# A change to a kernel

A Trainium2 kernel in raw Bass. Each change is traced through the code before it is run; then its result is given, and at the end why.

## The inputs

From the reference program:

~~~python
D_MODEL = 1024
BATCH = 1
SEQ = 512
DEPTH = 2
GRID_W = 64
CTX_LEN = 256
N_MIXERS = 4
MIX_CONV = 0
MIX_POOL = 1
MIX_MLA = 2
MIX_CHUNK = 3
BRANCH = D_MODEL
EPS = 1e-6
CONV_WIDTH = 31
POOL_WINDOWS = (2, 4, 8, 16)
POOL_GROUP = BRANCH // len(POOL_WINDOWS)
MLA_HEADS = D_MODEL // 128
MLA_NOPE = 128
MLA_ROPE = 64
MLA_V = 128
MLA_Q_RANK = 3 * D_MODEL // 8
MLA_KV_RANK = D_MODEL // 4
MLA_KVC = MLA_KV_RANK + MLA_ROPE
MLA_SCALE = (MLA_NOPE + MLA_ROPE) ** -0.5
ROPE_THETA = 10000.0
Q_BLOCK = 128
CHUNK = 128
CHUNK_GROUPS = 8
CHUNK_GC = BRANCH // CHUNK_GROUPS
N_MIXERS_2 = 2
FOURIER_GROUPS = 4
FOURIER_GROUP_DIM = D_MODEL // FOURIER_GROUPS
RET_HEADS = 4
RET_QK_DIM = D_MODEL // RET_HEADS
RET_V_DIM = 2 * RET_QK_DIM
RET_CHUNK = 128
ROPE_BASE = 10000.0
D_FF = -(-8 * D_MODEL // (3 * 256)) * 256
_drawn_inputs = setup_inputs
def setup_inputs(seed=0):
    out = dict(first_inputs(seed))
    for name, value in second_inputs(seed + 1).items():
        if name != "x":
            out[name + "_2"] = value
    return out
def setup_inputs(seed=0):
    import zlib
    import numpy as np
    out = dict(_drawn_inputs(seed))
    spreads = {}
    factors = {'norm_g': 3.66,
     'b_mod': 6.531,
     'cv_db': 8.0,
     'cv_ln_g': 8.0,
     'cv_ln_b': 24.666,
     'pl_scale': 6.11,
     'b_ada_2': 3.622,
     'norm_mix_g_2': 56.96,
     'norm_ffn_g_2': 7.585,
     'final_norm_g_2': 7.746,
     'b_ada_final_2': 4.284}
    for name, (base, spread) in spreads.items():
        noise = np.random.default_rng([zlib.crc32(name.encode()), seed]).standard_normal(out[name].shape)
        drawn = base * np.exp(spread * noise) if base else spread * noise
        out[name] = jnp.asarray(drawn.astype(out[name].dtype))
    for name, factor in factors.items():
        out[name] = (out[name] * factor).astype(out[name].dtype)
    return out
~~~

## The kernel

This version passes the check below. Parts that the changes do not touch are left out, as marked.

~~~python
from contextlib import ExitStack
import numpy as np
import concourse.bass as bass
from concourse import mybir
F32 = mybir.dt.float32
F32R = mybir.dt.float32r
ALU = mybir.AluOpType
ACT = mybir.ActivationFunctionType
P = 128
T = 512
D = 1024
DC = D // P
EPS = 1e-6
TAPS = 31
HALO = TAPS // 2
ROW = T + 2 * HALO
WINDOWS = (2, 4, 8, 16)
PAD = WINDOWS[-1] // 2
GROUPS = 4
GD = D // GROUPS
HEADS = 4
DK = D // HEADS
DV = 2 * DK
FF = -(-8 * D // (3 * 256)) * 256
FC = FF // P
PARTS = (8, 8, FC - 16)
SLOTS = 4
UNIT = 1024
MOD_COLS = 20 * DC
MOD_GROUPS = MOD_COLS // 4
MOD_1 = 12
V_C = 0
V_BIAS = V_C + 2 * DC
V_GAIN = V_BIAS + MOD_COLS
V_DW = V_GAIN + 7 * DC
V_DB = V_DW + TAPS * DC
V_LNG = V_DB + DC
V_LNB = V_LNG + DC
V_POOL = V_LNB + DC
V_COLS = V_POOL + DC
DVE_CHUNKS = ((0,), (2, 3), (4, 5), (6, 7))
PE_TAPS = 16
ACT_TAPS = 13
BUSY = {"std": 1, "norm": 2, "conv": 6, "squares": 3, "layer norm": 4, "first norm": 4}
SHIFT = [3 * DC * n for n in range(7)]
G_START = 4
FIRST_PLACES = 10
BY_VECTOR = 2
def due(j, first):
    upto = lambda j: 0 if j < first else min(j + 1, 2 * (j - first + 1))
    return range(upto(j - 1), upto(j))
def sums_before(m):
    return max(m - 1, 1)
def starts(parts):
    at, found = 0, {}
    for name, n in parts:
        found[name] = at
        at += n
    return found, at
def head_order(of):
    out = []
    for h in range(HEADS):
        out += [of("qk", h), of("v", h), of("sc", h)]
        if 0 < h < HEADS - 1:
            out.append(of("ro", h - 1))
        out += [of("g", h), of("av", h)]
    return out + [of("ro", HEADS - 2), of("ro", HEADS - 1)]
def both_ffn(layer, n_in, n_out):
    return [x for p, n in enumerate(PARTS)
            for x in ((f"in{layer}{p}", n_in(n)), (f"out{layer}{p}", n_out))]
# ... lines 71 to 81 left out
UH, RH = U0["qk2"] - U0["qk1"], R0["qk2"] - R0["qk1"]
# ... lines 83 to 87 left out
ZH = Z0["q2"] - Z0["q1"]
SH = {n: i + 1 for i, n in enumerate((2,))}
RB = {n: i + 2 for i, n in enumerate(n for n in SH if n != 2)}
# ... lines 91 to 94 left out
ZRH = ZR0["q2"] - ZR0["q1"]
STATS = ["n0", "cv", "n1", "n2", "n3", "n4"] + [f"h{h}" for h in range(HEADS)] + ["n5", "n6"]
ST = {name: i for i, name in enumerate(STATS)}
AHEAD = ('n2',)
# ... lines 99 to 102 left out
SPREAD = {s: i for i, s in enumerate(s for s in STATS if s != "n2")}
H0 = {n: DC * i for i, n in enumerate((0, 1, 3, 4, 5, 6))}
TW = T // 2 + 2
TAPS_FIRST = TAPS + 1 + 4 * TAPS
TAPS_LEFT = TAPS_FIRST + 2 * (TAPS - PE_TAPS)
def build_program(nc, t):
    with ExitStack() as ctx:
        sem = lambda name: ctx.enter_context(nc.semaphore(name))
        sb = lambda name, shape, dt=F32: ctx.enter_context(nc.sbuf_tensor(name, shape, dt))
# ... lines 112 to 118 left out
        sq = sb("sq", [P, T])
        ssum = sb("ssum", [P, T])
        diag = sb("diag", [P, T])
        rb = sb("rb", [P, T])
        ident = sb("ident", [P, P])
        ones = sb("ones", [P, P])
        vec = sb("vec", [P, V_COLS])
        c_1 = sb("c_1", [P, DC])
        c_2 = sb("c_2", [P, DC])
        mraw = sb("mraw", [P, MOD_COLS])
        mtmp = sb("mtmp", [P, SLOTS])
        mod = sb("mod", [P, MOD_COLS])
        aff = sb("aff", [P, DC])
# ... lines 132 to 139 left out
        def phase(*parts, above=8 * T):
            with ExitStack() as s:
                if above:
                    s.enter_context(nc.sbuf_tensor(f"above_{parts[0][0]}", [P, above], F32))
                return [s.enter_context(nc.sbuf_tensor(n, shape, dt)) for n, shape, dt in parts]
# ... lines 145 to 173 left out
        ps = lambda name: ctx.enter_context(nc.psum_tensor(name, [P, T], F32))
# ... lines 175 to 177 left out
        c_all = ctx.enter_context(nc.psum_tensor("c_all", [P, 2 * T], F32))
# ... lines 179 to 181 left out
        x_in = [sem(f"x_in{b}") for b in range(4)]
        vec_in, cnt_in, fr_in, rot_in, mask_in, y_out = (
            sem(n) for n in ("vec_in", "cnt_in", "fr_in", "rot_in", "mask_in", "y_out"))
        hi_done = sem("hi_done")
        lo_done = sem("lo_done")
        unit_used = sem("unit_used")
        tile_done = sem("tile_done")
        left = [sem(f"left_bank{b}") for b in range(SLOTS)]
        zeroed, const_ready, c_ready = sem("zeroed"), sem("const_ready"), sem("c_ready")
        msum_step, msum_copied = sem("msum_step"), sem("msum_copied")
        c_diag_ready, c_all_done = sem("c_diag_ready"), sem("c_all_done")
        first_sum, first_mod, x_sum = sem("first_sum"), sem("first_mod"), sem("x_sum")
        rb_ready, xr_ready = sem("rb_ready"), sem("xr_ready")
        mod_step = sem("mod_step")
        sq_ready, sum_step, sq_used = sem("sq_ready"), sem("sum_step"), sem("sq_used")
        pair_sum = sem("pair_sum")
        pool_tap = sem("pool_tap")
        dg_in, pe_taps = sem("dg_in"), sem("pe_taps")
        product_ready = sem("product_ready")
        v_done = sem("v_done")
        stat_done, std_ready, rstd_ready, bc_done, mean_done, centered, scaled = (
            sem(n) for n in ("stat_done", "std_ready", "rstd_ready", "bc_done", "mean_done", "centered", "scaled"))
        m_ready, hh_ready, hl_ready = sem("m_ready"), sem("hh_ready"), sem("hl_ready")
        z_ready, zh_ready, zl_ready = sem("z_ready"), sem("zh_ready"), sem("zl_ready")
        halo_ready, y_ready, tap_done, ln_silu = sem("halo_ready"), sem("y_ready"), sem("tap_done"), sem("ln_silu")
# ... lines 207 to 212 left out
        def wait_unit(eng, name, n, i=0, per=SLOTS):
            eng.wait_ge(unit_used, per * i + (U0[name] + n + 1))
        def wait_left(eng, name, n, i=0, per=SLOTS):
            eng.wait_ge(left[n % SLOTS], (per // SLOTS) * i + ((R0[name] + n) // SLOTS + 1))
        def at(buf, i):
            return buf[:, i, :] if isinstance(i, int) else buf[:, bass.ds(i, 1), :].rearrange("p a n -> p (a n)")
        block = ctx.enter_context(nc.Block())
        @block.sync
        def _(sp):
            def four(name, a, first, width=UNIT, i=0, per_u=SLOTS, per_a=SLOTS, fresh=False):
                for s in range(SLOTS):
                    if not fresh:
                        sp.wait_ge(lo_done, per_u * i + (U0[name] + s + 1 - SLOTS))
                    src = a[bass.ds(per_a * i + (first + s), 1)].rearrange("a p n -> p (a n)")
                    sp.dma_start(w_raw[:, s, 0:width], src).then_inc(raw_in[s], 16)
            def later(name, n):
                U0[f"{name}+{n}"] = U0[name] + SLOTS * n
                return f"{name}+{n}"
            def mods(g, i=0, per=1):
                for s in range(SLOTS):
                    if isinstance(g, int) and g == G_START:
                        sp.wait_ge(first_sum, FIRST_PLACES + s + 1)
                    else:
                        sp.wait_ge(msum_step, SLOTS * per * i + (SLOTS * (g - 1 - G_START) + s + 1))
                    src = t["w_mods"][bass.ds(SLOTS * per * i + (SLOTS * g + s), 1)].rearrange("a p n -> p (a n)")
                    sp.dma_start(mods_ring[:, s, :], src).then_inc(mods_in[s], 16)
            def first_blocks(a, b):
                for n in range(a, b):
                    if n >= FIRST_PLACES:
                        sp.wait_ge(first_sum, n - FIRST_PLACES + 1)
                    sp.dma_start(first_place(n), t["w_mods"][n]).then_inc(first_in[n % FIRST_PLACES], 16)
            sp.dma_start(vec[:], t["vectors"]).then_inc(vec_in, 16)
            for b in range(4):
                sp.dma_start(x[:, 2 * b:2 * b + 2, :], t["x_t"][:, 2 * b:2 * b + 2, :]).then_inc(x_in[b], 16)
            first_blocks(0, 2 * BY_VECTOR)
            four("cv_ab", t["cv_ab"], 0, fresh=True)
            first_blocks(2 * BY_VECTOR, 2 * DC)
            mods(4)
            with sp.Fori(1, 4) as i:
                four("cv_ab", t["cv_ab"], 0, i=i)
            sp.dma_start(cv_dg[:], t["cv_dg"]).then_inc(dg_in, 16)
            mods(5)
            for b in range(2):
                four(later("cv_g", b), t["cv_g"], SLOTS * b)
            four(later("cv_out", 0), t["cv_out"], 0)
            mods(6)
            four(later("cv_out", 1), t["cv_out"], SLOTS)
            mods(7)
            mods(8)
            mods(9)
            four(later("pl_v", 0), t["pl_v"], 0)
            sp.wait_ge(zl_ready, Z0["cv"] + DC)
            sp.dma_start(pl_cnt[:], t["pl_cnt"]).then_inc(cnt_in, 16)
            sp.dma_start(fr_raw, t["dft_feature"]).then_inc(fr_in, 16)
            four(later("pl_v", 1), t["pl_v"], SLOTS)
            mods(10)
# ... lines 269 to 309 left out
            def mask_load(h):
                sp.dma_start(mask[:], t["decay"][bass.ds(h, 1)].rearrange("a p n -> p (a n)")).then_inc(mask_in, 16)
            sp.wait_ge(zl_ready, Z0["f02"] + PARTS[2])
            sp.dma_start(rot[:], t["rotary"]).then_inc(rot_in, 16)
            mask_load(0)
            four("qk0", t["ret"], 0)
            four("v0", t["ret"], 4)
            four("g0", t["ret"], 8)
            four("qk1", t["ret"], 16)
            sp.wait_ge(zl_ready, Z0["p0"] + 4)
            mask_load(1)
            four("v1", t["ret"], 20)
            with sp.Fori(0, HEADS - 2) as h:
                four("ro0", t["ret"], 12, i=h, per_u=UH, per_a=16)
                four("g1", t["ret"], 24, i=h, per_u=UH, per_a=16)
                four("qk2", t["ret"], 32, i=h, per_u=UH, per_a=16)
                sp.wait_ge(zl_ready, ZH * h + (Z0["p1"] + 4))
                mask_load(h + 2)
                four("v2", t["ret"], 36, i=h, per_u=UH, per_a=16)
# ... lines 329 to 332 left out
            for c in range(DC):
                sp.wait_ge(out_ready, c + 1)
                sp.dma_start(t["y_t"][:, c, :], x[:, c, :]).then_inc(y_out, 16)
            sp.wait_ge(y_out, 16 * DC)
        @block.gpsimd
        def _(pool):
# ... lines 339 to 347 left out
            def lo_part(u, s):
                pool.wait_ge(hi_done, u + 1)
                pool.tensor_tensor(w_lo[:, s, :], w_raw[:, s, :], w_hi[:, s, :].bitcast(F32),
                                   ALU.subtract).then_inc(lo_done, 1)
# ... lines 352 to 374 left out
            def tap(k):
                product = (sq, diag)[(k - 1) % 2]
                if k < ACT_TAPS:
                    pool.wait_ge(pool_tap, k)
                    pool.tensor_scalar(product[:], cv_y[:, ROW + k:ROW + k + T],
                                       vec[:, V_DW + DC * k + 1:V_DW + DC * k + 2], None,
                                       ALU.mult).then_inc(product_ready, 1)
                pool.wait_ge(product_ready, k)
                if k >= ACT_TAPS:
                    pool.wait_ge(pool_tap, k)
                pool.tensor_tensor(cv_acc[:, 1, :], cv_acc[:, 1, :], product[:], ALU.add).then_inc(pool_tap, 1)
            y_and_lo_parts(0, 0)
            pool.wait_ge(y_ready, 2)
            pool.tensor_scalar(cv_acc[:, 1, :], cv_y[:, ROW:ROW + T], vec[:, V_DW + 1:V_DW + 2],
                               vec[:, V_DB + 1:V_DB + 2], ALU.mult, ALU.add).then_inc(pool_tap, 1)
            for i in range(1, 4):
                y_and_lo_parts(i, 4 * i - 3)
# ... lines 392 to 412 left out
        def _(act):
            def refill(name, s, i=0, per=SLOTS):
                u = U0[name] + s + SLOTS
                if u >= N_UNITS:
                    return
                act.wait_ge(raw_in[u % SLOTS], 16 * (per // SLOTS) * i + 16 * (u // SLOTS + 1))
                act.wait_ge(unit_used, per * i + (u + 1 - SLOTS))
                act.activation(w_hi[:, u % SLOTS, :], w_raw[:, u % SLOTS, :], ACT.Copy).then_inc(hi_done, 1)
            def square(stat, c, src, i=0, per=0):
                if SS0[stat] + c:
                    act.wait_ge(sum_step, per * i + (SS0[stat] + c))
                if c == 0 and ST[stat]:
                    act.wait_ge(stat_done, i + ST[stat])
                act.activation(sq[:], src, ACT.Square).then_inc(sq_ready, 1)
            def load_table(function):
                act.activation(spare[:], eps[:], function)
            def std(stat, n):
                act.wait_ge(stat_done, stat + 1)
                act.wait_ge(const_ready, 1)
                act.activation(stdev[:], ps_stat[:, 0:4], ACT.Sqrt, bias=eps[:], scale=1.0 / n).then_inc(std_ready, 1)
            def norm(n):
                for c in range(DC):
                    act.wait_ge(m_ready, H0[n] + c + 1)
                    act.activation(h_hi[:, c, :], m_buf[:, c % 2, :], ACT.Identity,
                                   bias=mod[:, SHIFT[n] + c:SHIFT[n] + c + 1]).then_inc(hh_ready, 1)
            def hi(dst, q):
                act.activation(dst, z_buf[:, q, :], ACT.Copy).then_inc(zh_ready, 1)
            def shift_hi(n, scale):
                act.activation(sh[:, :, 0], mod[:, SHIFT[n]:SHIFT[n] + DC], ACT.Copy, scale=scale).then_inc(sh_hi, 1)
            def scaled_hi(dst, n, chunks):
                for c in chunks:
                    act.wait_ge(aff_ready, n)
                    act.activation(dst[:, c, :], x[:, c, :], ACT.Copy, scale=aff[:, c:c + 1]).then_inc(xa_hi, 1)
            def out(name, stat, ahead=None, first=0, shift=None):
                for j in range(DC):
# ... lines 448 to 456 left out
                        scaled_hi(ahead, int(stat[1]), due(j, first))
                    if name != "pl_out" or j < SLOTS:
                        refill(name, j)
            act.wait_ge(const_ready, 1)
            act.wait_ge(vec_in, 16)
            act.activation(c_2[:], vec[:, V_C + DC:V_C + 2 * DC], ACT.Silu)
            act.activation(c_1[:], vec[:, V_C:V_C + DC], ACT.Silu).then_inc(c_ready, 1)
            load_table(ACT.Sqrt)
            for c in range(DC):
                if c % 2 == 0:
                    act.wait_ge(x_in[c // 2], 16)
                if c >= 2:
                    act.wait_ge(x_sum, max(c - 2, 1))
                act.activation((sq, rb)[c % 2][:], x[:, c, :], ACT.Square).then_inc(sq_ready, 1)
            std(ST["n0"], D)
            def first_hi(u):
                act.wait_ge(raw_in[u], 16)
                act.activation(w_hi[:, u, :], w_raw[:, u, :], ACT.Copy).then_inc(hi_done, 1)
            def first_h(c):
                bias = mod[:, c:c + 1]
                if c < BY_VECTOR:
                    act.wait_ge(m_ready, c + 1)
                    act.activation(h_hi[:, c, :], m_buf[:, c % 2, :], ACT.Identity, bias=bias).then_inc(hh_ready, 1)
                    return
                m = (ps_stat, ps_bc)[c % 2]
                act.wait_ge(xr_ready, c - BY_VECTOR + 1)
                act.wait_ge(first_mod, 2 * c + 2)
                act.wait_ge(hl_ready, max(c - 1, 1))
                act.activation(m[:], cv_g[:, c, :], ACT.Identity, bias=bias, scale=aff[:, c:c + 1]).then_inc(m_ready, 1)
                act.wait_ge(m_ready, c + 1)
                act.activation(h_hi[:, c, :], m[:], ACT.Copy).then_inc(hh_ready, 1)
            first_hi(0)
            first_hi(1)
            act.wait_ge(bc_done, 1)
            act.wait_ge(x_sum, DC - 1)
            act.activation(rb[:], ps_bc[:], ACT.Copy).then_inc(rb_ready, 1)
            first_h(0)
            first_hi(2)
            first_h(1)
            first_hi(3)
            for c in range(BY_VECTOR, DC):
                first_h(c)
            def ab(i):
                for q in range(2):
                    wait_unit(act, "cv_ab", 2 * q, i)
                    if not isinstance(i, int):
                        act.wait_ge(y_ready, 2 * i + (q - 1))
                    act.activation(cv_g[:, 2 * q, :], bank[2 * q][:], ACT.Copy).then_inc(left[2 * q], 1)
                    refill("cv_ab", 2 * q, i)
                    wait_unit(act, "cv_ab", 2 * q + 1, i)
                    act.activation(cv_g[:, 2 * q + 1, :], bank[2 * q + 1][:], ACT.Sigmoid).then_inc(left[2 * q + 1], 1)
                    refill("cv_ab", 2 * q + 1, i)
            ab(0)
# ... lines 510 to 512 left out
            def products(k, n):
                for m in range(k, k + n):
                    act.wait_ge(pool_tap, sums_before(m))
                    if m == ACT_TAPS:
                        act.wait_ge(product_ready, ACT_TAPS - 1)
                    act.activation((sq, diag)[(m - 1) % 2][:], cv_y[:, ROW + m:ROW + m + T], ACT.Copy,
                                   scale=vec[:, V_DW + DC * m + 1:V_DW + DC * m + 2]).then_inc(product_ready, 1)
            def gate_tile(j):
                wait_unit(act, "cv_g", j)
                act.activation(cv_g[:, j, :], bank[j % SLOTS][:], ACT.Silu).then_inc(left[j % SLOTS], 1)
                refill("cv_g", j)
# ... lines 524 to 531 left out
            for c in range(DC):
                act.wait_ge(centered, c + 1)
                if c >= 2:
                    act.wait_ge(pair_sum, c // 2)
                act.activation((sq, ssum)[c % 2][:], cv_acc[:, c, :], ACT.Square).then_inc(sq_ready, 1)
            std(ST["cv"], D)
            load_table(ACT.Silu)
            gate_tile(SLOTS)
            gate_tile(SLOTS + 1)
            for c in range(DC + 1):
                if c in (2, 5):
                    gate_tile(SLOTS + 2 + c // 3)
                if c < DC:
                    act.wait_ge(scaled, c + 1)
                    act.activation(cv_acc[:, c, :], cv_acc[:, c, :], ACT.Silu, bias=vec[:, V_LNB + c:V_LNB + c + 1],
                                   scale=vec[:, V_LNG + c:V_LNG + c + 1]).then_inc(ln_silu, 1)
                if c:
                    act.wait_ge(z_ready, ZR0["cv"] + c)
# ... lines 550 to 582 left out
            for n in range(8):
                act.wait_ge(tile_done, n + 1)
                act.activation(ab_hi[:, n % 4, (n // 4) * T:(n // 4 + 1) * T], fr_bank[n][:], ACT.Copy,
                               scale=rstd[:, n % 4:n % 4 + 1]).then_inc(ab_ready, 1)
            for k in range(GROUPS):
                act.wait_ge(tile_done, 8 + 3 * k + 1)
# ... lines 589 to 646 left out
            def gate_silu(name, s, h=0):
                wait_unit(act, name, s, h, UH)
                act.activation(sg[:, s, :], bank[s][:], ACT.Silu).then_inc(left[s], 1)
                refill(name, s, h, UH)
            def copy_result(h, n):
                for j in range(4):
                    act.wait_ge(tile_done, 8 * h + (TD_HEAD + 8 * n + 4 + j + 1))
                    act.activation(yh[:, j, :], bank[j][:], ACT.Copy).then_inc(left[j], 1)
            def head_squares(h, n):
                for j in range(4):
                    act.wait_ge(centered, 4 * h + (DC + 4 * n + j + 1))
                    square(f"h{n}", j, yh[:, j, :], h, SS0["h1"] - SS0["h0"])
# ... lines 659 to 719 left out
        def _(v):
            steps = {"mod": 0}
            def add_bias(a, n):
                v.wait_ge(msum_copied, -(-(a + n) // 4) - G_START)
                v.tensor_tensor(mod[:, a:a + n], mraw[:, a:a + n], vec[:, V_BIAS + a:V_BIAS + a + n],
                                ALU.add).then_inc(mod_step, 1)
                steps["mod"] += 1
            def prepare(n):
                add_bias(SHIFT[n], 2 * DC)
                v.wait_ge(mod_step, steps["mod"])
                v.scalar_tensor_tensor(aff[:], mod[:, SHIFT[n] + DC:SHIFT[n] + 2 * DC], 1.0,
                                       vec[:, V_GAIN + n * DC:V_GAIN + (n + 1) * DC], ALU.add,
                                       ALU.mult).then_inc(aff_ready, 1)
            def gate(n, j):
                c = SHIFT[n] + 2 * DC + j
                return mod[:, c:c + 1]
            def add_square(stat, c, i=0, per=0, per_sq=0):
                v.wait_ge(sq_ready, per_sq * i + (SQ0[stat] + c + 1))
                if SS0[stat] + c:
                    v.wait_ge(sum_step, per * i + (SS0[stat] + c))
                so_far = ps_stat if stat in AHEAD else ssum
                if c == 0:
                    v.tensor_copy(so_far[:], sq[:]).then_inc(sum_step, 1)
                else:
                    v.tensor_tensor((so_far if c < DC - 1 else ssum)[:], so_far[:], sq[:],
                                    ALU.add).then_inc(sum_step, 1)
            def shift_lo(n, scale):
                v.wait_ge(aff_ready, n)
                v.wait_ge(sh_hi, SH[n])
                v.scalar_tensor_tensor(sh[:, :, 1], mod[:, SHIFT[n]:SHIFT[n] + DC], scale, sh[:, :, 0].bitcast(F32),
                                       ALU.mult, ALU.subtract).then_inc(sh_lo, 1)
            def scaled_lo(dst_hi, dst_lo, stat, chunks):
                for c in chunks:
                    v.wait_ge(xa_hi, XA0[stat] + c + 1)
                    v.scalar_tensor_tensor(dst_lo[:, c, :], x[:, c, :], aff[:, c:c + 1], dst_hi[:, c, :].bitcast(F32),
                                           ALU.mult, ALU.subtract).then_inc(xa_lo, 1)
            def inverse(stat):
                v.wait_ge(std_ready, stat + 1)
                v.reciprocal(rstd[:], stdev[:]).then_inc(rstd_ready, 1)
            def norm(n, stat, lo=True):
                if STATS[stat] not in AHEAD:
                    prepare(n)
# ... lines 762 to 776 left out
            def sum_mods(g, i=0):
                sum_blocks(g, range(SLOTS), i)
                end_mods(g, i)
            def sum_blocks(g, blocks, i=0):
                if g > G_START:
                    v.wait_ge(msum_copied, i + (g - G_START))
                for s in blocks:
                    v.wait_ge(mods_in[s], 16 * i + 16 * (g - G_START + 1))
                    v.tensor_tensor_reduce(out=mods_ring[:, s, :], in0=mods_ring[:, s, :], in1=c_all[:], scale=1.0,
                                           scalar=0.0, op0=ALU.mult, op1=ALU.add,
                                           accum_out=mtmp[:, s:s + 1]).then_inc(msum_step, 1)
            def end_mods(g, i=0):
                v.wait_ge(msum_step, SLOTS * i + SLOTS * (g - G_START + 1))
                dst = mraw[:, 4 * g:4 * g + 4] if isinstance(i, int) else mraw[:, bass.ds(4 * i + 4 * g, 4)]
                v.tensor_copy(dst, mtmp[:]).then_inc(msum_copied, 1)
            def c_diagonal(column):
                for k in range(DC):
                    v.tensor_scalar(c_diag[:, k * P:(k + 1) * P], ident[:], column(k), None,
                                    ALU.mult).then_inc(c_diag_ready, 1)
            def z_free(z, i=0, per=0):
                if not isinstance(i, int) or per * i + z >= 2:
                    v.wait_ge(zl_ready, per * i + (z - 1))
            def lo(dst, hi, z, q, i=0, per=0):
                v.wait_ge(zh_ready, per * i + (z + 1))
                v.tensor_tensor(dst, z_buf[:, q, :], hi, ALU.subtract).then_inc(zl_ready, 1)
            def out(name, n, stat, per_unit=1, g=None, upto=2, ahead=None, first=0, shift=None):
                for j in range(DC):
# ... lines 804 to 808 left out
                    v.scalar_tensor_tensor(x[:, j, :], bank[j % SLOTS][:], gate(n, j), x[:, j, :],
                                           ALU.mult, ALU.add).then_inc(left[j % SLOTS], 1)
                    if stat is not None and j < (DC if ahead else DC - 1):
                        add_square(stat, j)
                    if ahead is not None:
                        if j == first and shift:
                            shift_lo(int(stat[1]), shift)
                        scaled_lo(*ahead, stat, due(j, first))
            def first_sums(c):
                for n in (2 * c, 2 * c + 1):
                    col = DC * (n % 2) + n // 2
                    v.wait_ge(first_in[n % FIRST_PLACES], 16 * (n // FIRST_PLACES + 1))
                    v.tensor_tensor_reduce(out=first_place(n), in0=first_place(n), in1=c_all[:], scale=1.0, scalar=0.0,
                                           op0=ALU.mult, op1=ALU.add,
                                           accum_out=mraw[:, col:col + 1]).then_inc(first_sum, 1)
            def first_mods(c):
                two = lambda b, a: b[:, a + c:a + c + DC + 1:DC]
                v.wait_ge(first_sum, 2 * c + 2)
                v.tensor_tensor(two(mod, 0), two(mraw, 0), two(vec, V_BIAS), ALU.add).then_inc(first_mod, 1)
                v.wait_ge(first_mod, 2 * c + 1)
                v.scalar_tensor_tensor(aff[:, c:c + 1], mod[:, DC + c:DC + c + 1], 1.0,
                                       vec[:, V_GAIN + c:V_GAIN + c + 1], ALU.add, ALU.mult).then_inc(first_mod, 1)
            def first_m(c):
                v.wait_ge(first_mod, 2 * c + 2)
                v.scalar_tensor_tensor(m_buf[:, c % 2, :], x[:, c, :], aff[:, c:c + 1], ps_bc[:],
                                       ALU.mult, ALU.mult).then_inc(m_ready, 1)
            def first_lo(c):
                v.wait_ge(hh_ready, c + 1)
                h = h_hi[:, c, :].bitcast(F32)
                if c < BY_VECTOR:
                    v.scalar_tensor_tensor(h_lo[:, c, :], m_buf[:, c % 2, :], mod[:, c:c + 1], h, ALU.add,
                                           ALU.subtract).then_inc(hl_ready, 1)
                else:
                    v.tensor_tensor(h_lo[:, c, :], (ps_stat, ps_bc)[c % 2][:], h, ALU.subtract).then_inc(hl_ready, 1)
            v.wait_ge(const_ready, 1)
            v.wait_ge(c_ready, 1)
            c_diagonal(lambda k: c_1[:, k:k + 1])
            for c in range(1, DC):
                v.wait_ge(sq_ready, c + 1)
                if c == 1:
                    v.tensor_tensor(ssum[:], sq[:], rb[:], ALU.add).then_inc(x_sum, 1)
                else:
                    v.wait_ge(x_sum, c - 1)
                    v.tensor_tensor(ssum[:], ssum[:], (sq, rb)[c % 2][:], ALU.add).then_inc(x_sum, 1)
            v.wait_ge(vec_in, 16)
            v.wait_ge(c_all_done, 1)
            first_sums(0)
            first_mods(0)
            inverse(ST["n0"])
            v.wait_ge(rb_ready, 1)
            first_m(0)
            first_sums(1)
            first_mods(1)
            first_lo(0)
            first_m(1)
            for c in range(BY_VECTOR, DC):
                first_sums(c)
                first_mods(c)
                first_lo(c - 1)
            first_lo(DC - 1)
            sum_mods(G_START)
            acc = (ps_bc, ps_stat)
            def first_tap(q, c, k, bias=True):
                y, weight = cv_y[:, c * ROW + k:c * ROW + k + T], vec[:, V_DW + DC * k + c:V_DW + DC * k + c + 1]
                if bias:
                    v.tensor_scalar(acc[q][:], y, weight, vec[:, V_DB + c:V_DB + c + 1], ALU.mult,
                                    ALU.add).then_inc(tap_done, 1)
                else:
                    v.tensor_scalar(acc[q][:], y, weight, None, ALU.mult).then_inc(tap_done, 1)
            def later_tap(q, c, k, out=None):
                if isinstance(k, int):
                    y, weight = cv_y[:, c * ROW + k:c * ROW + k + T], vec[:, V_DW + DC * k + c:V_DW + DC * k + c + 1]
                else:
                    y, weight = cv_y[:, bass.ds(k + c * ROW, T)], vec[:, bass.ds(DC * k + (V_DW + c), 1)]
                v.scalar_tensor_tensor(acc[q][:] if out is None else out, y, weight, acc[q][:], ALU.mult,
                                       ALU.add).then_inc(tap_done, 1)
            v.wait_ge(y_ready, 1)
            first_tap(0, 0, 0)
# ... lines 887 to 894 left out
            v.wait_ge(tap_done, TAPS)
            v.tensor_tensor(cv_acc[:, 0, :], acc[0][:], cv_acc[:, 0, :], ALU.add).then_inc(tap_done, 1)
            done = TAPS + 1
            for chunks in DVE_CHUNKS[1:]:
# ... lines 899 to 914 left out
            for q, c in enumerate(DVE_CHUNKS[-1]):
                v.wait_ge(tap_done, done + q - 1)
                v.tensor_tensor(cv_acc[:, c, :], bank[q][:], cv_acc[:, c, :], ALU.add).then_inc(tap_done, 1)
            sum_mods(5)
            add_bias(SHIFT[0] + 2 * DC, DC)
            v.wait_ge(mean_done, 1)
            for c in range(DC + 1):
                if c < DC:
                    v.scalar_tensor_tensor(cv_acc[:, c, :], bank[2][:], -1.0 / D, cv_acc[:, c, :],
                                           ALU.mult, ALU.add).then_inc(centered, 1)
                if c >= 2 and c % 2 == 0:
                    v.wait_ge(sq_ready, SQ0["cv"] + c)
                    if c > 2:
                        v.wait_ge(sq_used, c // 2 - 1)
                    v.tensor_tensor(diag[:], sq[:], ssum[:], ALU.add).then_inc(pair_sum, 1)
            sum_blocks(6, (0, 1))
            inverse(ST["cv"])
            sum_blocks(6, (2,))
            v.wait_ge(bc_done, SPREAD["cv"] + 1)
            for c in range(DC + 2):
# ... lines 935 to 941 left out
                if c >= 2:
                    n = c - 2
                    lo(f_lo[:, n, :], f_hi[:, n, :].bitcast(F32), Z0["cv"] + n, n % 2)
            v.wait_ge(mod_step, steps["mod"])
            sum_blocks(6, (3,))
            end_mods(6)
# ... lines 948 to 958 left out
            for j in range(DC):
# ... lines 960 to 962 left out
                while span < w:
                    length -= span
                    dst = pl_s[:, span.bit_length() % 2, :]
                    v.tensor_tensor(dst[:, 0:length], src[:, 0:length], src[:, span:span + length],
                                    ALU.add).then_inc(win_step, 1)
                    ws += 1
                    v.wait_ge(win_step, ws)
# ... lines 970 to 1008 left out
            def both_halves(q, sine):
                half, back = slice(0, T // 2 + 1), slice(1, T // 2)
                v.scalar_tensor_tensor(z_buf[:, q, half], sine[:, half], sign[:, q:q + 1], s_buf[:, 0, half],
                                       ALU.mult, ALU.add)
                return v.scalar_tensor_tensor(z_buf[:, q, T - 1:T // 2:-1], sine[:, back], sign[:, 1 - q:2 - q],
                                              s_buf[:, 0, back], ALU.mult, ALU.add)
# ... lines 1015 to 1058 left out
            SSH = SS0["h1"] - SS0["h0"]
# ... lines 1060 to 1082 left out
            def zr_before(n, half):
                if n == 0:
                    return ZR0["qk0"] + 2
                return ZR0[f"q{n}"] if half == 0 else ZR0[f"k{n}"]
# ... lines 1087 to 1101 left out
            def head_add(h, n, tiles=range(DC)):
                for j in tiles:
                    wait_unit(v, f"ro{n}", j // 2, h, UH)
                    v.scalar_tensor_tensor(x[:, j, :], bank[j % SLOTS][:], gate(4, j), x[:, j, :],
                                           ALU.mult, ALU.add).then_inc(left[j % SLOTS], 1)
            def head_sum(h, n):
                ss = SS0[f"h{n}m"]
                for j in range(4):
                    wait_left(v, f"av{n}", j, h, RH)
                v.wait_ge(sum_step, SSH * h + ss)
                v.tensor_tensor(ssum[:], yh[:, 0, :], yh[:, 1, :], ALU.add).then_inc(sum_step, 1)
                for j in (2, 3):
                    v.wait_ge(sum_step, SSH * h + (ss + j - 1))
                    v.tensor_tensor(ssum[:], ssum[:], yh[:, j, :], ALU.add).then_inc(sum_step, 1)
            def head_center(h, n):
                v.wait_ge(mean_done, h + (n + 2))
                for j in range(4):
                    v.scalar_tensor_tensor(yh[:, j, :], ps_bc[:], -1.0 / DV, yh[:, j, :],
                                           ALU.mult, ALU.add).then_inc(centered, 1)
            def head_sum_squares(h, n):
                for j in range(4):
                    add_square(f"h{n}", j, h, SSH, 4)
            def head_gate(h, n):
                for j in range(4):
                    wait_left(v, f"g{n}", j, h, RH)
                    v.tensor_tensor(yh[:, j, :], yh[:, j, :], sg[:, j, :], ALU.mult).then_inc(scaled, 1)
            def head_result(h, n, y_hi, y_lo):
                z0 = Z0[f"y{n}"]
                v.wait_ge(bc_done, h + (SPREAD[f"h{n}"] + 1))
                for j in range(5):
                    if j < 4:
                        v.wait_ge(scaled, 4 * h + (DC + 4 * n + j + 1))
                        z_free(z0 + j, h, ZH)
                        v.tensor_tensor(z_buf[:, j % 2, :], yh[:, j, :], ps_bc[:], ALU.mult).then_inc(z_ready, 1)
                    if j:
                        m = j - 1
                        lo(y_lo[:, m, :], y_hi[:, m, :].bitcast(F32), z0 + m, m % 2, h, ZH)
# ... lines 1139 to 1143 left out
            def middle(h, n):
                head_sum(h, n)
                head_center(h, n)
                head_sum_squares(h, n)
                rotary(0, h, n + 1)
                inverse(h + ST[f"h{n}"])
                rotary(1, h, n + 1)
                head_gate(h, n)
                head_result(h, n, f_hi, f_lo)
                head_rest(h, n + 1)
# ... lines 1154 to 1173 left out
        def _(pe):
            def three(out, w_h, w_l, m_h, m_l, start, stop):
                pe.matmul(out, w_h, m_h, start=start, stop=False)
                pe.matmul(out, w_h, m_l, start=False, stop=False)
                return pe.matmul(out, w_l, m_h, start=False, stop=stop)
            def bank_ready(name, n, i=0, per=SLOTS):
                before = (R0[name] + n) // SLOTS
                if not isinstance(i, int) or before:
                    pe.wait_ge(left[n % SLOTS], (per // SLOTS) * i + before)
            def unit_ready(name, n, i=0, per=SLOTS):
                pe.wait_ge(lo_done, per * i + (U0[name] + n + 1))
            def tile(s, k, a_hi, a_lo, chunks, offset=0):
                w = slice((offset + k) * P, (offset + k + 1) * P)
                return three(bank[s][:], w_hi[:, s, w], w_lo[:, s, w], a_hi[:, k, :], a_lo[:, k, :],
                             k == 0, k == chunks - 1)
# ... lines 1189 to 1207 left out
            def h_part(n):
                return lambda k: pe.wait_ge(hl_ready, H0[n] + k + 1)
            def z_part(name):
                return lambda k: pe.wait_ge(zl_ready, Z0[name] + k + 1)
            def keep_busy(n, out):
                for _ in range(n):
                    pe.matmul(out[:], ones[:], vec[:, 0:T], start=True, stop=True)
            def columns(src, start, stop):
                for j in range(4):
                    last = pe.matmul(ps_stat[:, j:j + 1], src[:, j * P:(j + 1) * P], ones[:, 0:1],
                                     start=start and j == 0, stop=stop and j == 3)
                return last
            def stat(name, i=0, per=0):
                if name in AHEAD or name[0] == "h":
                    pe.wait_ge(sum_step, per * i + (SS0[name] + (4 if name[0] == "h" else DC)))
                    columns(ssum, True, True).then_inc(stat_done, 1)
                    return
                pe.wait_ge(sum_step, SS0[name] + DC - 1)
                columns(ssum, True, False)
                pe.wait_ge(sq_ready, SQ0[name] + DC)
                columns(sq, False, True).then_inc(stat_done, 1)
                keep_busy(BUSY["std"], ps_bc)
            def spread(s):
                pe.wait_ge(rstd_ready, s + 1)
                for j in range(4):
                    last = pe.matmul(ps_bc[:, j * P:(j + 1) * P], rstd[:, j:j + 1].to_broadcast([P, P]), ident[:],
                                     start=True, stop=True)
                last.then_inc(bc_done, 1)
            def mean(n):
                pe.wait_ge(sum_step, n)
                pe.matmul(ps_bc[:], ones[:], ssum[:], start=True, stop=True).then_inc(mean_done, 1)
            def out(name, a_hi, a_lo, ready, together=SLOTS):
                four_tiles(name, 0, a_hi, a_lo, ready=ready, together=together)
                four_tiles(name, SLOTS, a_hi, a_lo)
            def spread_c(n):
                for k in range(DC):
                    pe.wait_ge(c_diag_ready, DC * n + k + 1)
                    last = pe.matmul(c_all[:, k * P:(k + 1) * P], ones[:], c_diag[:, k * P:(k + 1) * P],
                                     start=True, stop=True)
                last.then_inc(c_all_done, 1)
            pe.wait_ge(const_ready, 1)
            spread_c(0)
            pe.wait_ge(x_sum, DC - 1)
            columns(ssum, True, True).then_inc(stat_done, 1)
            pe.wait_ge(vec_in, 16)
            keep_busy(BUSY["std"], bank[0])
            spread(ST["n0"])
            keep_busy(BUSY["first norm"], bank[0])
            four_tiles("cv_ab", 0, h_hi, h_lo, ready=h_part(0), upto=DC - 2)
            with pe.Fori(1, 4) as i:
                four_tiles("cv_ab", 0, h_hi, h_lo, i=i)
            four_tiles("cv_g", 0, h_hi, h_lo)
            pe.wait_ge(dg_in, 16)
            for q, c in enumerate(DVE_CHUNKS[-1]):
                pe.wait_ge(y_ready, c + 1)
                bank_ready("cv_g", SLOTS + q)
# ... lines 1264 to 1276 left out
            def pair_columns(c):
                pe.wait_ge(pair_sum, c + 1)
                columns(diag, c == 0, c == DC // 2 - 1).then_inc(stat_done if c == DC // 2 - 1 else sq_used, 1)
            between = {5: lambda: pair_columns(0), 8: lambda: pair_columns(1), 11: lambda: pair_columns(2),
                       14: lambda: pair_columns(3), 19: lambda: spread(ST["cv"])}
# ... lines 1282 to 1361 left out
            def ffn(layer, n):
                for p, chunks in enumerate(PARTS):
                    name = f"in{layer}{p}"
                    if p == 0:
                        four_tiles(name, 0, h_hi, h_lo, ready=h_part(n))
                    with pe.Fori(1 if p == 0 else 0, chunks // 2) as i:
                        four_tiles(name, 0, h_hi, h_lo, i=i)
                    four_tiles(f"out{layer}{p}", 0, f_hi, f_lo, chunks, ready=z_part(f"f{layer}{p}"),
                               together=2)
                    four_tiles(f"out{layer}{p}", SLOTS, f_hi, f_lo, chunks)
# ... lines 1372 to 1375 left out
            SSH = SS0["h1"] - SS0["h0"]
            def qk_units(h, n, units):
                for s in units:
                    unit_ready(f"qk{n}", s, h, UH)
                    bank_ready(f"qk{n}", s, h, RH)
                    for k in range(DC):
                        last = tile(s, k, h_hi, h_lo, DC)
                    last.then_inc(unit_used, 1)
# ... lines 1384 to 1413 left out
            def scores(h, n):
                z = Z0["qk0"] + 4 if n == 0 else Z0[f"k{n}"] + 2
                pe.wait_ge(zl_ready, ZH * h + z)
                for j in range(4):
                    bank_ready(f"sc{n}", j, h, RH)
                    cols = slice(j * P, (j + 1) * P)
                    for c in range(2):
                        last = three(bank[j][:], qk_hi[:, 2 + c, cols], qk_lo[:, 2 + c, cols],
                                     qk_hi[:, c, :], qk_lo[:, c, :], c == 0, c == 1)
                    last.then_inc(tile_done, 1)
            def project_unit(h, n, u, y_hi, y_lo, tiles=(0, 1)):
                unit_ready(f"ro{n}", u, h, UH)
                for d in tiles:
                    bank_ready(f"ro{n}", 2 * u + d, h, RH)
                    for k in range(4):
                        w = slice((4 * d + k) * P, (4 * d + k + 1) * P)
                        last = three(bank[(2 * u + d) % SLOTS][:], w_hi[:, u, w], w_lo[:, u, w], y_hi[:, k, :],
                                     y_lo[:, k, :], k == 0, k == 3)
                if tiles[-1] == 1:
                    last.then_inc(unit_used, 1)
            def project(h, n, y_hi, y_lo):
                def share(u, d, k):
                    w = slice((4 * d + k) * P, (4 * d + k + 1) * P)
                    return three(bank[(2 * u + d) % SLOTS][:], w_hi[:, u, w], w_lo[:, u, w], y_hi[:, k, :],
                                 y_lo[:, k, :], k == 0, k == 3)
# ... lines 1439 to 1451 left out
            def gate(h, n, units=range(SLOTS)):
                for s in units:
                    unit_ready(f"g{n}", s, h, UH)
                    bank_ready(f"g{n}", s, h, RH)
                    for k in range(DC):
                        last = tile(s, k, h_hi, h_lo, DC)
                    last.then_inc(unit_used, 1)
            def result(h, n):
                pe.wait_ge(zl_ready, ZH * h + (Z0[f"p{n}"] + 4))
                for j in range(4):
                    bank_ready(f"av{n}", j, h, RH)
                    cols = slice(j * P, (j + 1) * P)
                    for s in range(4):
                        last = three(bank[j][:], v_hi[:, s, cols], v_lo[:, s, cols], f_hi[:, 4 + s, :],
                                     f_lo[:, 4 + s, :], s == 0, s == 3)
                    last.then_inc(tile_done, 1)
# ... lines 1468 to 1470 left out
            def middle(h, n):
                gate(h, n)
                result(h, n)
                qk_units(h, n + 1, (0,))
                mean(SSH * h + (SS0[f"h{n}m"] + 3))
                qk_units(h, n + 1, (1, 2))
                stat(f"h{n}", h, SSH)
                qk_units(h, n + 1, (3,))
                spread(h + ST[f"h{n}"])
                v_units(h, n + 1, range(SLOTS))
                scores(h, n + 1)
# ... lines 1482 to 1517 left out
TD_HEAD = 8 + 3 * GROUPS
def tiles_of(w):
    k, n = w.shape
    return w.reshape(k // P, P, n // P, P).transpose(2, 1, 0, 3).reshape(n // P, P, k)
def columns(v):
    return v.reshape(-1, P).T
# ... lines 1524 to 1593 left out
def kernel(**inputs):
    import concourse.bacc as bacc
    from concourse.bass_utils import run_bass_kernel_spmd
    arrays = {n: np.ascontiguousarray(v) for n, v in layout({k: np.asarray(v) for k, v in inputs.items()}).items()}
    arrays.update(tables())
    nc = bacc.Bacc("TRN2", target_bir_lowering=False, num_devices=1)
    t = {n: nc.dram_tensor(n + "_in", v.shape, F32, kind="ExternalInput").ap() for n, v in arrays.items()}
    t["y_t"] = nc.dram_tensor("y_t", (P, DC, T), F32, kind="ExternalOutput").ap()
    build_program(nc, t)
    y = run_bass_kernel_spmd(nc, [{n + "_in": v for n, v in arrays.items()}], core_ids=[0]).results[0]["y_t"]
    return np.ascontiguousarray(y.transpose(1, 0, 2).reshape(D, T).T[None])
~~~

## The check

Each version is built for the chip and then run in the instruction-level simulator with its race detector on. The run must end, and the outputs must be finite and agree with the reference within bounds. A version can fail by a data race, a semaphore race, a deadlock, NaN or inf, wrong values, a read of memory that it has not written, or a refusal by the build. The simulator fills memory that was never written with NaN and refuses most reads of bytes that still belong to an earlier tile. The race detector takes semaphore waits and drains, with what follows from them, as order. Queue order serves between TensorE's matmuls and transposes, except in the row-tile case below; on another engine it does not order a compute instruction's write after an earlier compute instruction's read, whatever the distance. It also counts as data races, when nothing orders them, two engines on one PSUM bank and 32-partition quadrant, reads included; two matmuls from different row tiles of one tiling mode into one bank and quadrant; and two Pool instructions in which different Q7 cores both read or both write the same 16 partitions, the cores being counted from each operand's start partition. A wait on an engine's compute instruction covers its earlier compute instructions. Most reads of SBUF or PSUM bytes last written under another tensor's name are refused, padding included.

## Change 1, to the kernel above

~~~diff
--- before.py
+++ after.py
@@ -191,6 +191,7 @@
         msum_step, msum_copied = sem("msum_step"), sem("msum_copied")
         c_diag_ready, c_all_done = sem("c_diag_ready"), sem("c_all_done")
         first_sum, first_mod, x_sum = sem("first_sum"), sem("first_mod"), sem("x_sum")
+        x_used, gain_ready = sem("x_used"), sem("gain_ready")
         rb_ready, xr_ready = sem("rb_ready"), sem("xr_ready")
         mod_step = sem("mod_step")
         sq_ready, sum_step, sq_used = sem("sq_ready"), sem("sum_step"), sem("sq_used")
@@ -244,11 +245,11 @@
             sp.dma_start(vec[:], t["vectors"]).then_inc(vec_in, 16)
             for b in range(4):
                 sp.dma_start(x[:, 2 * b:2 * b + 2, :], t["x_t"][:, 2 * b:2 * b + 2, :]).then_inc(x_in[b], 16)
-            first_blocks(0, 2 * BY_VECTOR)
             four("cv_ab", t["cv_ab"], 0, fresh=True)
-            first_blocks(2 * BY_VECTOR, 2 * DC)
+            first_blocks(0, 2 * DC)
+            four("cv_ab", t["cv_ab"], 0, i=1)
             mods(4)
-            with sp.Fori(1, 4) as i:
+            with sp.Fori(2, 4) as i:
                 four("cv_ab", t["cv_ab"], 0, i=i)
             sp.dma_start(cv_dg[:], t["cv_dg"]).then_inc(dg_in, 16)
             mods(5)
@@ -466,15 +467,23 @@
                 if c % 2 == 0:
                     act.wait_ge(x_in[c // 2], 16)
                 if c >= 2:
-                    act.wait_ge(x_sum, max(c - 2, 1))
+                    act.wait_ge(x_sum, c // 2)
                 act.activation((sq, rb)[c % 2][:], x[:, c, :], ACT.Square).then_inc(sq_ready, 1)
-            std(ST["n0"], D)
+            def first_mods(c):
+                act.wait_ge(first_sum, 2 * c + 2)
+                act.wait_ge(gain_ready, 1)
+                act.activation(aff[:, c:c + 1], mraw[:, DC + c:DC + c + 1], ACT.Identity,
+                               bias=mod[:, DC + c:DC + c + 1],
+                               scale=vec[:, V_GAIN + c:V_GAIN + c + 1]).then_inc(first_mod, 1)
+                act.activation(mod[:, c:c + 1], mraw[:, c:c + 1], ACT.Identity,
+                               bias=vec[:, V_BIAS + c:V_BIAS + c + 1]).then_inc(first_mod, 1)
             def first_hi(u):
                 act.wait_ge(raw_in[u], 16)
                 act.activation(w_hi[:, u, :], w_raw[:, u, :], ACT.Copy).then_inc(hi_done, 1)
             def first_h(c):
                 bias = mod[:, c:c + 1]
                 if c < BY_VECTOR:
+                    act.wait_ge(first_mod, 2 * c + 2)
                     act.wait_ge(m_ready, c + 1)
                     act.activation(h_hi[:, c, :], m_buf[:, c % 2, :], ACT.Identity, bias=bias).then_inc(hh_ready, 1)
                     return
@@ -486,15 +495,15 @@
                 act.wait_ge(m_ready, c + 1)
                 act.activation(h_hi[:, c, :], m[:], ACT.Copy).then_inc(hh_ready, 1)
             first_hi(0)
+            std(ST["n0"], D)
             first_hi(1)
             act.wait_ge(bc_done, 1)
-            act.wait_ge(x_sum, DC - 1)
+            act.wait_ge(x_sum, DC // 2)
             act.activation(rb[:], ps_bc[:], ACT.Copy).then_inc(rb_ready, 1)
-            first_h(0)
             first_hi(2)
-            first_h(1)
             first_hi(3)
-            for c in range(BY_VECTOR, DC):
+            for c in range(DC):
+                first_mods(c)
                 first_h(c)
             def ab(i):
                 for q in range(2):
@@ -821,15 +830,8 @@
                     v.tensor_tensor_reduce(out=first_place(n), in0=first_place(n), in1=c_all[:], scale=1.0, scalar=0.0,
                                            op0=ALU.mult, op1=ALU.add,
                                            accum_out=mraw[:, col:col + 1]).then_inc(first_sum, 1)
-            def first_mods(c):
-                two = lambda b, a: b[:, a + c:a + c + DC + 1:DC]
-                v.wait_ge(first_sum, 2 * c + 2)
-                v.tensor_tensor(two(mod, 0), two(mraw, 0), two(vec, V_BIAS), ALU.add).then_inc(first_mod, 1)
+            def first_m(c):
                 v.wait_ge(first_mod, 2 * c + 1)
-                v.scalar_tensor_tensor(aff[:, c:c + 1], mod[:, DC + c:DC + c + 1], 1.0,
-                                       vec[:, V_GAIN + c:V_GAIN + c + 1], ALU.add, ALU.mult).then_inc(first_mod, 1)
-            def first_m(c):
-                v.wait_ge(first_mod, 2 * c + 2)
                 v.scalar_tensor_tensor(m_buf[:, c % 2, :], x[:, c, :], aff[:, c:c + 1], ps_bc[:],
                                        ALU.mult, ALU.mult).then_inc(m_ready, 1)
             def first_lo(c):
@@ -843,27 +845,24 @@
             v.wait_ge(const_ready, 1)
             v.wait_ge(c_ready, 1)
             c_diagonal(lambda k: c_1[:, k:k + 1])
-            for c in range(1, DC):
-                v.wait_ge(sq_ready, c + 1)
-                if c == 1:
-                    v.tensor_tensor(ssum[:], sq[:], rb[:], ALU.add).then_inc(x_sum, 1)
-                else:
-                    v.wait_ge(x_sum, c - 1)
-                    v.tensor_tensor(ssum[:], ssum[:], (sq, rb)[c % 2][:], ALU.add).then_inc(x_sum, 1)
             v.wait_ge(vec_in, 16)
+            v.scalar_tensor_tensor(mod[:, DC:2 * DC], vec[:, V_BIAS + DC:V_BIAS + 2 * DC], 1.0,
+                                   vec[:, V_GAIN:V_GAIN + DC], ALU.add, ALU.mult).then_inc(gain_ready, 1)
+            for p in range(DC // 2):
+                v.wait_ge(sq_ready, 2 * p + 2)
+                if p >= 2:
+                    v.wait_ge(x_used, p - 1)
+                v.tensor_tensor((ssum, diag)[p % 2][:], sq[:], rb[:], ALU.add).then_inc(x_sum, 1)
+            inverse(ST["n0"])
             v.wait_ge(c_all_done, 1)
             first_sums(0)
-            first_mods(0)
-            inverse(ST["n0"])
             v.wait_ge(rb_ready, 1)
             first_m(0)
             first_sums(1)
-            first_mods(1)
             first_lo(0)
             first_m(1)
             for c in range(BY_VECTOR, DC):
                 first_sums(c)
-                first_mods(c)
                 first_lo(c - 1)
             first_lo(DC - 1)
             sum_mods(G_START)
@@ -1247,8 +1246,10 @@
                 last.then_inc(c_all_done, 1)
             pe.wait_ge(const_ready, 1)
             spread_c(0)
-            pe.wait_ge(x_sum, DC - 1)
-            columns(ssum, True, True).then_inc(stat_done, 1)
+            for p in range(DC // 2):
+                pe.wait_ge(x_sum, p + 1)
+                last = p == DC // 2 - 1
+                columns((ssum, diag)[p % 2], p == 0, last).then_inc(stat_done if last else x_used, 1)
             pe.wait_ge(vec_in, 16)
             keep_busy(BUSY["std"], bank[0])
             spread(ST["n0"])
~~~

### Trace

1. The hunks in order.
   - New semaphores `x_used` and `gain_ready`.
   - Sync: all 16 first blocks are issued after the fresh `cv_ab`. `cv_ab` i=1 is issued before `mods(4)`, and the Fori becomes 2..3.
   - ScalarE squares wait for `x_sum >= c // 2`. A ScalarE `first_mods` writes `aff` and `mod`. `std` moves behind `first_hi(0)`, and `first_h` gains a `first_mod` wait.
   - The rb copy waits for `x_sum >= 4`. The loop now pairs `first_mods(c)` with `first_h(c)`.
   - VectorE: its `first_mods` is removed and `first_m` waits for `2 * c + 1`. `mod[:, DC:2*DC]` is precomputed. Four pair sums go into `ssum` and `diag`, and `inverse` comes earlier.
   - TensorE: four `columns` calls accumulate into `ps_stat`.

2. Square buffers.
   - c=0 writes `sq` and c=1 writes `rb`. Pair 0 waits for `sq_ready >= 2` and raises `x_sum` to 1.
   - c=2 and c=3 wait for 1, c=4 and c=5 for 2, c=6 and c=7 for 3. Each overwrite therefore follows the pair that read the buffer.
   - Pair 3 waits for `sq_ready >= 8`. The total stays 8, so the later `SQ0` offsets hold.

3. Pair-sum buffers.
   - p=0 writes `ssum` and p=1 writes `diag`.
   - p=2 writes `ssum` again after `x_used >= 1`, which sits on the last matmul of the p=0 columns. p=3 writes `diag` after `x_used >= 2`.
   - TensorE increments `x_used` for p=0, 1, 2 and `stat_done` for p=3, so `stat_done` reaches 1 as before. The reads are ordered both ways.

4. Do the PSUM accumulation flags hold?
   - At p=0, j=0 has start=True and clears the bank's bits. Columns 1 to 3 then find clear bits and overwrite. Pairs 1 to 3 carry start=False and add in all four columns.
   - The Trainium skill's PSUM page states exactly this rule: the first matmul clears the bits of the whole bank, and the others overwrite or add by the bit.
   - No other matmul enters `ps_stat` in between, since `keep_busy` uses `bank[0]` and comes later. ScalarE reads the bank only after `stat_done`.

5. The rb copy overwrites a buffer last read by pair 3. `act.wait_ge(x_sum, DC // 2)` asks for 4, the last pair, which closes it.

6. Later users of `diag`.
   - The Pool engine writes it as a tap product after `y_ready >= 2`.
   - The printed `cv_ab` path puts ScalarE's bank reads behind `unit_used`, and TensorE issues those units after the statistics matmuls. ScalarE itself has also waited for `x_sum` 4.
   - The body of `y_and_lo_parts` is partly left out, but y is a product of those results. The new early use of `diag` ends long before, and its first reader follows a write under the same name.

7. The algebra of the affine.
   - VectorE writes `mod[:, DC+c] = (bias + 1) * gain` after `vec_in`.
   - ScalarE computes `aff = mraw * gain + mod[:, DC+c]`, which is (raw + bias + 1) * gain. The shift is raw + bias.
   - Column check: block n=2c goes to column c and n=2c+1 to `DC + c`, matching both reads.
   - Does anyone need the old scale in `mod[:, DC:2*DC]`? The printed `prepare(n)` serves the later norms at `SHIFT[n]`, and the gate of norm 0 starts at 2*DC. No printed reader remains.
   - The operands are legal: Identity with per-partition scale and bias is the stated ScalarE function `func(scale * in + bias)`.

8. Waits removed with VectorE's `first_mods`.
   - Its wait `first_sum >= 2c+2` moves to ScalarE, where `mraw` is now read. `gain_ready` orders the `mod` read.
   - `first_m(c)` needs only `aff`; count 2c+1 is the `aff` instruction, which comes first in the pair. All `first_mod` increments come from ScalarE in order.
   - `first_h(0)` and `first_h(1)` read `mod[:, c]`, written by ScalarE itself. The Trainium skill's VectorE page reports stale same-engine reads for a ScalarE accumulator operand too. The added `act.wait_ge(first_mod, 2 * c + 2)` covers this, and for c >= 2 the old wait remains.
   - `first_lo(0)` and `first_lo(1)` on VectorE read `mod[:, c:c+1]` after `hh_ready >= c + 1`. That activation follows the ScalarE write, so the wait covers it.
   - The later `prepare(1)` write of `aff` comes after `first_lo(7)`, hence after `hh_ready` 8.

9. Is there a cycle between ScalarE and VectorE?
   - c=0: VectorE sums blocks 0 and 1, `first_sum` 2. ScalarE issues `first_mods(0)`, `first_mod` 2. VectorE's `first_m(0)` gives `m_ready` 1, and `first_h(0)` gives `hh_ready` 1.
   - c=1: `first_sums(1)` gives 4, with nothing new in front. `first_lo(0)` takes `hh_ready` 1, and `first_m(1)` takes `first_mod >= 3` from `first_mods(1)`. `first_h(1)` follows.
   - c=4: ScalarE needs `first_sum` 10. VectorE issues `first_sums(4)` after `first_lo(2)`, which needs `hh_ready` 3, already given. `first_h(4)` needs `hl_ready` 3 from `first_lo(2)`.
   - c=7: `first_sum` 16 comes after `first_lo(5)`, which needs `hh_ready` 6. `first_h(7)` needs `hl_ready` 6, the same `first_lo(5)`. The chain advances.

10. PSUM banks in that chain.
    - `first_h(3)` writes `ps_bc` after `hl_ready >= 2`, and `first_m(1)` precedes `first_lo(1)` on VectorE, so the last `ps_bc` multiply is covered.
    - c=4 writes `ps_stat` after `first_lo(2)` has read it. The new `first_mods` touches SBUF only, so no bank meets two engines.

11. Startup order.
    - `std` now waits behind `first_hi(0)`, which needs `raw_in[0] >= 16`. That DMA is issued with `fresh=True` and no wait.
    - VectorE's `inverse` waits for `std_ready` before any block sum. The chain x_sum, TensorE, `stat_done`, `std` has no dependence on `first_sum`, and `spread_c(0)` needs only the diagonals issued earlier.
    - `spread` then gives `bc_done` for the rb copy.

12. Sync queue.
    - Blocks 10 to 15 wait for `first_sum` 1 to 6, met in step 9.
    - `cv_ab` i=1 waits for `lo_done >= s + 1`, at most 4. That needs `first_hi(3)`, issued before any `first_mods`, and the Pool lo parts, which TensorE needs before its first results anyway. No printed dependence leads from them to `mods(4)`.
    - Block sums 7 to 16 need blocks already issued, and `mods(4)` then waits for at most 14.
    - i=2 waits for `lo_done >= s + 5`, so no two loads of one slot are in flight, and i=1, 2, 3 are each loaded once.
    - Where `first_place` lies is left out, but each place keeps its `first_sum` wait.

13. Does any left-out line still wait for `x_sum` above 4? Every printed wait was lowered, and nothing printed shows another. Two more semaphores are a small growth.

14. Forecast: no fault is found. The riskiest new access is the rewrite of `ssum` at p=2 while TensorE reads pair 0, closed by `v.wait_ge(x_used, p - 1)`. Next is ScalarE's fresh `mod` bias, closed by the added `first_mod` wait. A pass is expected.

Verdict before the run: it passes the check (chance of passing: 88 in 100).

### Result

The version passed the check. It also gave the right result on a Trainium2 chip.

## Why change 1 passed

A near version failed with a data race:

~~~text
RaceCondition: Single-core race (core 0)
READ(mod) without proper synchronization with prior op WRITE(mod) which is Activation instruction #19, but this READ is only synchronized with Activation instructions through #18.
Prior Instruction I-1785 : ACT Activation out=[dt.float32@mod_set:[[160, 128], [1, 1]]] in=[dt.float32@mraw_set:[[160, 128], [1, 1]], dt.float32@vec_set+16:[[512, 128], [1, 1]], 1, 0] func=ActivationFunctionType.Identity  update:S[first_mod]++1
[cut]
~~~

From that version to this one:

~~~diff
--- before.py
+++ after.py
@@ -484,4 +484,5 @@
                 bias = mod[:, c:c + 1]
                 if c < BY_VECTOR:
+                    act.wait_ge(first_mod, 2 * c + 2)
                     act.wait_ge(m_ready, c + 1)
                     act.activation(h_hi[:, c, :], m_buf[:, c % 2, :], ACT.Identity, bias=bias).then_inc(hh_ready, 1)
~~~

The weakest place is the shift that ScalarE now computes for itself. `first_mods(c)` issues two activations: the first writes `aff` and the second writes `mod[:, c:c + 1]`, each adding 1 to `first_mod`. `first_h(c)` then reads that column as its bias.

For `c < BY_VECTOR`, `act.wait_ge(m_ready, c + 1)` reaches back only through VectorE's `first_m`, which waits for `2 * c + 1`. That count covers the `aff` write, not the `mod` write.

The near version lacked `act.wait_ge(first_mod, 2 * c + 2)`. Its message names the write: I-1785, `in` from `mraw` and `vec+16`, updating `first_mod`, Activation #19, while the reader was "only synchronized with Activation instructions through #18". `V_BIAS` is 16, so this is the shift write of column 0, and #18 is the `aff` write. The message cuts off the reader, which is likely the `h_hi` activation of `first_h(0)`.

The deciding rule comes from the check and agrees with the message: the race detector takes semaphore waits and drains as order, so ScalarE's queue order alone does not order its read after its own write. The ordering facts come from the code, and the Trainium skill's VectorE page reports a similar stale same-engine read of a ScalarE accumulator output.

Before the change VectorE wrote both values, and `m_ready` was raised by `first_m`, a later VectorE compute instruction, which protected the bias. The added line restores that protection.

The trace in hindsight. The forecast was right. Step 8 decided it: it found that ScalarE reads `mod[:, c]` "written by ScalarE itself" and closed this with `act.wait_ge(first_mod, 2 * c + 2)`, the very line the near version lacked. It also saw that count 2c+1 stands for `aff` alone. Steps 6, 12 and 13 rested partly on left-out lines: the body of `y_and_lo_parts`, the location of `first_place`, and any unseen wait on `x_sum`. The pass settles these for the checker, and the correct chip result agrees. No chip result is shown for the near version.

To carry over. When work moves onto the engine that consumes it and one semaphore counts two results in turn, check which count each reader's chain of waits covers. A detour through another engine may cover only the first result and leave the same-engine read of the second unordered.
